# A change to a kernel

A Trainium2 kernel in raw Bass for eight cores. Each change is traced through the code before it is run; then its result is given, and at the end why.

## The inputs

From the reference program:

~~~python
D_MODEL = 1024
BATCH = 1
SEQ = 512
DEPTH = 1
PLE_DIM = 256
GRID_W = 64
ATTN_HEAD_DIM = 64
ATTN_HEADS = (D_MODEL // 2) // ATTN_HEAD_DIM
ATTN_KV_HEADS = ATTN_HEADS // 4
RET_HEAD_DIM = 128
RET_HEADS = (D_MODEL // 2) // RET_HEAD_DIM
ATTN_Q_W = ATTN_HEADS * ATTN_HEAD_DIM
ATTN_KV_W = ATTN_KV_HEADS * ATTN_HEAD_DIM
RET_W = RET_HEADS * RET_HEAD_DIM
IN_SPLITS = (ATTN_Q_W, ATTN_KV_W, ATTN_KV_W, RET_W, RET_W, RET_W, RET_W, D_MODEL, D_MODEL)
IN_W = ATTN_Q_W + 2 * ATTN_KV_W + 4 * RET_W + 2 * D_MODEL
D_FF = 4 * D_MODEL
Q_BLOCK = 128
RET_CHUNK = 128
ROPE_THETA = 10000.0
NORM_EPS = 1e-6
GN_EPS = 1e-5
kernel_name = "hybrid_gqa_retention_gated_encoder"
_drawn_inputs = setup_inputs
def setup_inputs(seed: int = 0) -> dict:
    key = jax.random.key(seed)
    ks = jax.random.split(key, 20)
    f32 = jnp.float32
    def w(k, shape, fan_in):
        return jax.random.normal(k, shape, f32) * (fan_in ** -0.5)
    def gain(k, shape):
        return 1.0 + 0.05 * jax.random.normal(k, shape, f32)
    gamma0 = 1.0 - 2.0 ** (-5.0 - jnp.arange(RET_HEADS, dtype=f32))
    logit0 = jnp.log(gamma0) - jnp.log1p(-gamma0)
    decay_logit = logit0[None, None, :] + 0.05 * jax.random.normal(ks[5], (DEPTH, 2, RET_HEADS), f32)
    return {
        "x": jax.random.normal(ks[0], (BATCH, SEQ, D_MODEL), f32),
        "p": jax.random.normal(ks[1], (DEPTH, BATCH, SEQ, PLE_DIM), f32),
        "mix_norm": gain(ks[2], (DEPTH, D_MODEL)),
        "w_in": w(ks[3], (DEPTH, D_MODEL, IN_W), D_MODEL),
        "attn_q_norm": gain(ks[4], (DEPTH, ATTN_HEAD_DIM)),
        "attn_k_norm": gain(ks[6], (DEPTH, ATTN_HEAD_DIM)),
        "ret_decay_logit": decay_logit,
        "ret_norm_gain": gain(ks[7], (DEPTH, RET_W)),
        "w_attn_o": w(ks[8], (DEPTH, ATTN_Q_W, D_MODEL), ATTN_Q_W),
        "w_ret_o": w(ks[9], (DEPTH, RET_W, D_MODEL), RET_W),
        "w_out": w(ks[10], (DEPTH, D_MODEL, D_MODEL), D_MODEL),
        "mlp_norm": gain(ks[11], (DEPTH, D_MODEL)),
        "w_up": w(ks[12], (DEPTH, D_MODEL, D_FF), D_MODEL),
        "w_down": w(ks[13], (DEPTH, D_FF, D_MODEL), D_FF),
        "ple_norm": gain(ks[14], (DEPTH, D_MODEL)),
        "w_ple_gate": w(ks[15], (DEPTH, D_MODEL, D_MODEL), D_MODEL),
        "w_ple": w(ks[16], (DEPTH, PLE_DIM, D_MODEL), PLE_DIM),
        "final_norm": gain(ks[17], (D_MODEL,)),
    }
def setup_inputs(seed=0):
    import zlib
    import numpy as np
    out = dict(_drawn_inputs(seed))
    spreads = {}
    factors = {'attn_q_norm': 8.0, 'attn_k_norm': 8.0, 'ret_norm_gain': 3.557, 'ple_norm': 27.29}
    for name, (base, spread) in spreads.items():
        noise = np.random.default_rng([zlib.crc32(name.encode()), seed]).standard_normal(out[name].shape)
        drawn = base * np.exp(spread * noise) if base else spread * noise
        out[name] = __import__('jax').numpy.asarray(drawn.astype(out[name].dtype))
    for name, factor in factors.items():
        out[name] = (out[name] * factor).astype(out[name].dtype)
    return out
~~~

## The kernel

This version passes the check below. Parts that the changes do not touch are left out, as marked.

~~~python
from contextlib import ExitStack
import numpy as np
import concourse.bass as bass
from concourse import mybir
ALU = mybir.AluOpType
ACT = mybir.ActivationFunctionType
AX = mybir.AxisListType
F32 = mybir.dt.float32
I32 = mybir.dt.int32
CORES = 8
P = 128
D = 1024
SEQ = 512
FF = 4 * D
C = 512
TOK = SEQ // CORES
NT = SEQ // P
KD = D // P
HD, NH, KV = 64, 8, 2
RHD, RH = 128, 4
GRID_W = 64
NORM_EPS, GN_EPS = 1e-6, 1e-5
SLAB = 1024
RING = 34
# ... lines 25 to 37 stand in the diff
S_UP0 = S_OUT + 8
S_UP1 = S_UP0 + 8
# ... lines 40 to 44 left out
S_DN3 = S_DN2 + 8
S_PG = S_DN3 + 8
# ... lines 47 to 52 stand in the diff
B_MLP, B_PLE, B_OFF = 0, 8, 16
B_IOTA = B_OFF + 4
# ... lines 55 to 64 left out
R_FIN = 0
R_RET = R_FIN + C
R_QG = R_RET + 2 * RHD
# ... lines 68 to 75 stand in the diff
    with ctx:
        sem = lambda name: ctx.enter_context(nc.semaphore(name))
# ... lines 78 to 109 stand in the diff
        o_t, ry_t = akv_room[:, 0:2 * P], akv_room[:, 2 * P:4 * P]
        ak_t = sb("attn_keys_turned", SEQ)[:, :]
        s_ga = ak_t
        q_t = sb("queries_turned", 4 * P)[:, :]
        mask_room = sb("masks", NT * RH * TOK)
        mask = mask_room[:, :].rearrange("p (t h n) -> p t h n", t=NT, h=RH)
# ... lines 116 to 118 left out
        xt = sb("x_own", C)[:, :]
        pa = sb("parameters_a", A_END)
        two = sb("half_sums", P)[:, :]
# ... lines 122 to 128 stand in the diff
        ms, work = small[:, 10:18], [small[:, 18 + 8 * n:26 + 8 * n] for n in range(5)]
        rs = small[:, 58:66]
        mx, nb, den, rden = (small[:, 66 + 4 * n:70 + 4 * n] for n in range(4))
        lt = small[:, 82:122].rearrange("p (a n) -> p a n", n=8)
        lg = small[:, 122:130]
        stats = small[:, 130:142].rearrange("p (a n) -> p a n", a=2)
# ... lines 135 to 140 stand in the diff
        off, iota = pb[:, B_OFF:B_IOTA], pb[:, B_IOTA:B_P]
        fin_g, ret_g = spread_rows[:, R_FIN:R_RET], spread_rows[:, R_RET:R_QG]
# ... lines 143 to 148 left out
        cos_ao, sin_ao = pb[:, B_OCA:B_OSA], pb[:, B_OSA:B_END]
        ps = [ctx.enter_context(nc.psum_tensor(f"bank{b}", [P, C], F32)) for b in range(8)]
# ... lines 151 to 165 stand in the diff
        s_qs, s_qn, s_rqr, s_rqn, s_qt, s_qte = (sem(n) for n in (
            "queries_scaled", "queries_rotated", "ret_queries_read", "ret_queries_rotated", "queries_turned",
            "queries_turned_copied"))
        s_sc, s_mx, s_exp, s_prob, s_pt, s_pte = (sem(n) for n in (
# ... lines 170 to 176 stand in the diff
        s_rgr, s_rgs = sem("ret_gate_read"), sem("ret_gate_sigmoid")
        s_ry, s_ryt, s_ryte = sem("ret_out_ready"), sem("ret_out_turned"), sem("ret_out_turned_copied")
        s_gate, s_aom, s_ple = sem("gate_sigmoids"), sem("attn_branch_gated"), sem("embedding_copied")
        s_mg, s_mt, s_mte = sem("merged_ready"), sem("merged_turned"), sem("merged_turned_copied")
        s_x1, s_x1t, s_x1te = sem("mid_ready"), sem("mid_turned"), sem("mid_turned_copied")
        s_ss1, s_sum1, s_r2 = sem("mid_squares"), sem("mid_squares_summed"), sem("mid_factor")
        s_eps = sem("epsilon_column")
        s_pg_part = [sem(f"last_slab_part{j}_landed") for j in range(2)]
        s_outa, s_x3g, s_r4 = (sem(n) for n in ("out_second_half_ready", "final_x_gained", "final_factor"))
        s_relu, s_ht, s_hte = sem("hidden_relu"), sem("hidden_turned"), sem("hidden_turned_squared")
# ... lines 187 to 194 left out
        def _(sp):
            def first_load(s):
                sp.dma_start(raw[:, s, :], one_slab(s)).then_inc(s_first[s], 16)
            def group_load(s):
                if s >= RING:
                    sp.wait_ge(s_used, s - RING + GROUP)
# ... lines 201 to 207 stand in the diff
            first_load(1)
# ... lines 209 to 211 left out
            sp.dma_start(pb[:, :], par_b).then_inc(s_pb, 16)
            for s in range(4, SLABS - GROUP, GROUP):
                group_load(s)
            for s in range(SLABS - GROUP, SLABS - 1):
                sp.wait_ge(s_used, s - RING + 1)
                sp.dma_start(raw[:, s % RING, :], one_slab(s)).then_inc(s_last[s - SLABS + GROUP], 16)
            sp.wait_ge(s_used, SLABS - RING)
            for j in range(2):
                part = slice(j * C, (j + 1) * C)
                sp.dma_start(raw[:, (SLABS - 1) % RING, part], one_slab(SLABS - 1)[:, part]).then_inc(s_pg_part[j], 16)
            sp.wait_ge(s_fin, 1)
            sp.dma_start(out[:, 0:256], xt[:, 0:256]).then_inc(s_out, 16)
# ... lines 224 to 230 stand in the diff
            def landed(s):
                if s < GROUP:
                    pe.wait_ge(s_first[s], 16)
                elif s >= SLABS - GROUP:
                    pe.wait_ge(s_last[s - SLABS + GROUP], 16)
                else:
                    pe.wait_ge(s_slab[s % RING // GROUP], 16 * (s // RING + (s % RING >= GROUP)))
            def own_slab(s, bank, lhs, first, last):
                landed(s)
                for hh in range(2):
                    m = pe.matmul(ps[bank][hh * TOK:(hh + 1) * TOK, :], lhs, raw[:, s % RING, hh * C:(hh + 1) * C],
                                  start=first, stop=last)
                m.then_inc(s_used, 1)
            def turn(bank, at, src):
                return pe.transpose(ps[bank][:, at:at + P], src, ident)
            own_h = lambda k: xg[:, k, 0:TOK]
# ... lines 247 to 318 stand in the diff
                turn(7, b * P, q_n[:, b * P:(b + 1) * P])
            pe.wait_ge(s_rqn, 1)
# ... lines 321 to 328 stand in the diff
                for v in range(KV):
# ... lines 330 to 336 stand in the diff
                    m = turn(4 + n, t * P, prob[:, n, t * P:(t + 1) * P])
# ... lines 338 to 402 stand in the diff
            for a in range(2):
                m = turn(7, a * P, y_n[:, a * P:(a + 1) * P])
# ... lines 405 to 414 left out
            def eight_slabs(s0, bank, copied):
                for n in range(KD):
                    if n in (0, 4):
# ... lines 418 to 424 stand in the diff
                for n in ks:
# ... lines 426 to 492 left out
        def _(act):
            steps = 0
            def step(ins):
                nonlocal steps
                ins.then_inc(s_act, 1)
# ... lines 498 to 550 stand in the diff
                    if p0 // 32 % 2 == 0:
                        src = part[rows, 0:CORES].unsqueeze(2)
                    else:
# ... lines 554 to 568 stand in the diff
                act.wait_ge(ready, n)
                act.activation(x_sq[:, 0:src.shape[-1]], src, ACT.Square, accum_out=ss[:, col:col + 1]).then_inc(done, 1)
            square_sum(xt, s_x1, 2, 0, s_ss1)
            for f in range(4):
                act.wait_ge(s_used, S_UP[f] + 8)
# ... lines 574 to 604 left out
        def _(dve):
            steps = 0
            def step(ins):
                nonlocal steps
                ins.then_inc(s_dve, 1)
                steps += 1
            def settle():
                dve.wait_ge(s_dve, steps)
# ... lines 613 to 631 left out
            def rsqrt_of_sum(dst, total):
# ... lines 633 to 645 left out
                step(dve.tensor_scalar(c_, a_, h2, b_, ALU.mult, ALU.add))
# ... lines 647 to 681 stand in the diff
            settle()
# ... lines 683 to 695 left out
            settle()
# ... lines 697 to 704 stand in the diff
            step(dve.tensor_tensor(r_sq, r_all, r_all, ALU.mult))
            dve.wait_ge(s_pb, 16)
            dve.wait_ge(s_gains, 2)
# ... lines 708 to 767 left out
            for a, dst in enumerate((q_1, q_2)):
# ... lines 769 to 775 stand in the diff
            for h in range(RH):
# ... lines 777 to 780 left out
                if h < RH - 1:
                    step(ins)
# ... lines 783 to 788 stand in the diff
                settle()
                if n == 0:
                    dve.wait_ge(s_qt, 1)
                dve.tensor_scalar(nb[:, n:n + 1], mx[:, n:n + 1], -(HD ** -0.5), None, ALU.mult).then_inc(s_mx, 1)
            for n in range(4):
                dve.wait_ge(s_exp, n + 1)
# ... lines 795 to 833 stand in the diff
            for a in range(2):
                step(dve.bn_stats(stats[:, a, :], y[:, a * P:(a + 1) * P]))
# ... lines 836 to 847 left out
            dve.tensor_tensor(y_n, y_n, gate_r, ALU.mult).then_inc(s_ry, 1)
# ... lines 849 to 855 stand in the diff
            for c in range(2):
                step(dve.tensor_tensor(s_gr[:, halves[c]], ps[5][:, halves[c]], s_gr[:, halves[c]], ALU.mult))
                settle()
                dve.tensor_tensor(mg[:, halves[c]], mg[:, halves[c]], s_gr[:, halves[c]], ALU.add).then_inc(s_mg, 1)
            def turned_halves(banks, gain, ready, done):
                for c in range(2):
                    dve.wait_ge(ready, c + 1)
                    blocks = slice(2 * c, 2 * c + 2)
# ... lines 864 to 866 left out
                    else:
                        ins = dve.tensor_tensor(turned[:, blocks, :, :], src,
                                                gain[:, blocks, :].unsqueeze(3).to_broadcast([P, 2, 2, TOK]), ALU.mult)
# ... lines 870 to 876 stand in the diff
            dve.wait_ge(s_sum1, 1)
            step(dve.tensor_scalar(ms[:, 0:1], ps[2][:, 0:1], 1.0 / D, NORM_EPS, ALU.mult, ALU.add))
            settle()
            dve.reciprocal(r2, ms[:, 0:1]).then_inc(s_r2, 1)
            dve.wait_ge(s_used, S_DN3 + 8)
# ... lines 882 to 913 left out
def token_order(c):
    own = np.arange(c * TOK, (c + 1) * TOK)
    return np.concatenate([own, np.arange(0, c * TOK), np.arange((c + 1) * TOK, SEQ)])
# ... lines 917 to 933 left out
def pack(w_in, w_attn_o, w_ret_o, w_out, w_up, w_down, w_ple_gate, w_ple):
    a, kv, r = NH * HD, KV * HD, RH * RHD
    ends = np.cumsum([0, a, kv, kv, r, r, r, r, D, D])
    aq, wk, wv, rq, rkw, rvw, rgw, ga, gr = (w_in[:, ends[n]:ends[n + 1]] for n in range(9))
    rows = lambda w: w.reshape(-1, P, w.shape[1])
    def several(w, n):
        k, width = w.shape[0] // P, w.shape[1]
        return w.reshape(k // n, n, P, width).transpose(0, 2, 1, 3).reshape(k // n, P, n * width)
# ... lines 942 to 944 left out
    w_attn_o = w_attn_o.reshape(KV, 2, 2, HD, D).transpose(1, 2, 0, 3, 4).reshape(a, D)
    turned = lambda w: rows(w)[K_ORDER]
    def last_gate(first, width, n, bank):
        w = turned(w_ple_gate).reshape(KD, P, 2, C)[:, :, :, first:first + width].reshape(KD // n, n, P, 2 * width)
        return w.transpose(0, 2, 1, 3).reshape(KD // n, P, 2 * n * width)
# ... lines 950 to 959 stand in the diff
    from concourse.bass_utils import run_bass_kernel_spmd
    a = {k: np.asarray(v) for k, v in inputs.items()}
    x, p = a["x"][0], a["p"][0, 0]
    blocks = lambda v: v.T.reshape(v.shape[1] // P, P, v.shape[0]).transpose(1, 0, 2)
# ... lines 964 to 966 left out
    slabs = pack(*(a[n][0] for n in ("w_in", "w_attn_o", "w_ret_o", "w_out", "w_up", "w_down", "w_ple_gate", "w_ple")))
    ident = np.eye(P, dtype=np.float32)
    par_a = np.concatenate([spread(a["ret_decay_logit"][0].reshape(-1)), columns(a["mix_norm"][0]), ident], axis=1)
    ret_g = a["ret_norm_gain"][0].reshape(2, 2, RHD).transpose(1, 0, 2).reshape(2, 2 * RHD)
# ... lines 971 to 973 left out
    for c in range(CORES):
        mine = slice(c * TOK, (c + 1) * TOK)
        off, iota, tables = shape_tables(c)
        par_b = np.concatenate([
# ... lines 978 to 984 stand in the diff
    out = nc.dram_tensor("out_x", [P, C], F32, kind="ExternalOutput").ap()
# ... lines 986 to 989 left out
~~~

## The check

Each version is built for the chip and then run in the instruction-level simulator with its race detector on. The run must end, and the outputs must be finite and agree with the reference within bounds. A version can fail by a data race, a semaphore race, a deadlock, NaN or inf, wrong values, a read of memory that it has not written, or a refusal by the build. The simulator fills memory that was never written with NaN and refuses most reads of bytes that still belong to an earlier tile.

## Change 1, to the kernel above

~~~diff
--- before.py
+++ after.py
@@ -25,13 +25,12 @@
 GROUP = 2
 S_AKV = 0
 S_Q = S_AKV + 2
-S_RV = S_Q + 8
-S_RG = S_RV + 4
+S_RK = S_Q + 8
+S_RG = S_RK + 4
 S_GA = S_RG + 4
-S_GR0 = S_GA + 8
-S_RK = S_GR0 + 4
-S_GR1 = S_RK + 4
-S_AO = S_GR1 + 4
+S_GR = S_GA + 8
+S_RV = S_GR + 8
+S_AO = S_RV + 4
 S_PLE = S_AO + 4
 S_RO = S_PLE + 2
 S_OUT = S_RO + 4
@@ -47,6 +46,7 @@
 SLABS = S_PG + 8
 PG_GROUPS = ((0, 256, 2, 5), (256, 128, 4, 1), (384, 128, 4, 7))
 S_UP, S_DN = (S_UP0, S_UP1, S_UP2, S_UP3), (S_DN0, S_DN1, S_DN2, S_DN3)
+Z_BANKS = ((5, 6), (7, 0))
 K_ORDER = [4 * hh + b for b in range(4) for hh in range(2)]
 A_DEC, A_MIX, A_ID = 0, 8, 16
 A_END = A_ID + P
@@ -68,8 +68,6 @@
 R_KG = R_QG + HD
 R_END = R_KG + HD
 WARM_UP = 10
-X_PARTS = (0, 2, 4, 6, 8)
-X_PART = [j for j in range(len(X_PARTS) - 1) for _ in range(X_PARTS[j], X_PARTS[j + 1])]
 RSQRT_FIT = (-1.46239252, 1.8235263, -1.13487417, 0.27374106)
 def build(nc, slabs, x_all, par_a, par_b, par_r, out):
     ctx = ExitStack()
@@ -78,32 +76,31 @@
         sb = lambda n, w, dt=F32: ctx.enter_context(nc.sbuf_tensor(n, [P, w], dt))
         raw = sb("raw_slabs", RING * SLAB)[:, :].rearrange("p (s n) -> p s n", s=RING)
         x_room = sb("x_all", KD * SEQ)[:, :]
-        xr = x_room.rearrange("p (k n) -> p k n", k=KD)
-        rk_t = x_room[:, 0:RH * SEQ].rearrange("p (h n) -> p h n", h=RH)
-        rv = x_room[:, RH * SEQ:2 * RH * SEQ].rearrange("p (t n) -> p t n", t=NT)
+        x_tok = x_room.rearrange("p (t n) -> p t n", t=NT)
+        rk_t = sb("ret_keys_turned", 2 * SEQ)[:, :].rearrange("p (h n) -> p h n", h=2)
         hid_t = x_room[:, 0:4 * C].rearrange("p (f b h n) -> p f b h n", f=4, b=4, h=2)
         g_room = sb("x_gained", KD * SEQ)
         xg = g_room[:, :].rearrange("p (k n) -> p k n", k=KD)
         mg = g_room[:, 0:C]
         turned = g_room[:, C:2 * C].rearrange("p (b h n) -> p b h n", b=4, h=2)
         room_a = sb("work_a", 4 * C)
-        sq = room_a[:, 0:3 * C].rearrange("p (b n) -> p b n", b=3)
-        sq_sum = room_a[:, 3 * C:4 * C]
         ak_1, ak_2, ak_n = room_a[:, 0:C], room_a[:, C:2 * C], room_a[:, 2 * C:3 * C]
-        rk_cos, rk_sin = room_a[:, 0:SEQ], room_a[:, SEQ:2 * SEQ]
+        z_t = room_a[:, :].rearrange("p (k n) -> p k n", k=KD)
         room_b = sb("work_b", 4 * C)
+        sq = room_b[:, :].rearrange("p (b n) -> p b n", b=2)
         q_s, q_1, q_2, q_n = (room_b[:, n * 256:(n + 1) * 256] for n in range(4))
         rq_1, rq_2, rq_n = (room_b[:, n * 256:(n + 1) * 256] for n in range(4, 7))
         prob = room_b[:, :].rearrange("p (n j) -> p n j", n=4)
+        rp_t = room_b[:, 0:2 * C].rearrange("p (t n) -> p t n", t=NT)
         relu = room_b[:, 0:2 * C].rearrange("p (b n) -> p b n", b=2)
         x_sq = room_b[:, 2 * C:3 * C]
         room_c = sb("work_c", 4 * C)
+        rk_cos, rk_sin = room_c[:, 0:SEQ], room_c[:, SEQ:2 * SEQ]
         p_t = room_c[:, :].rearrange("p (t v b n) -> p t v b n", t=NT, v=KV, b=2)
-        rp_t = room_c[:, 0:2 * C].rearrange("p (t n) -> p t n", t=NT)
-        y, y_n = (room_c[:, 2 * C + n * 256:2 * C + (n + 1) * 256] for n in range(2))
-        gate_r, sig_r = (room_a[:, 3 * C + n * 256:3 * C + (n + 1) * 256] for n in range(2))
+        y, y_n = (room_c[:, n * 256:(n + 1) * 256] for n in range(2))
         room_d = sb("work_d", 2 * C)
         rot_1, rot_2 = room_d[:, 0:C], room_d[:, C:2 * C]
+        gate_r, sig_r = (room_d[:, C + n * 256:C + (n + 1) * 256] for n in range(2))
         delta, e_1, e_2 = (room_d[:, n * 256:(n + 1) * 256] for n in range(3))
         akv_room = sb("attn_keys_values", NT * 256)
         akv = akv_room[:, :].rearrange("p (t n) -> p t n", t=NT)
@@ -122,7 +119,6 @@
         spread_rows = sb("spread_rows", R_END)[:, :]
         two_rows = room_d[0:2, :]
         pb = sb("parameters_b", B_END)
-        ones = sb("ones", P)[:, :]
         small = sb("small", 160)
         r_all, r_own, r_sq = small[:, 0:4], small[:, 4:5], small[:, 5:9]
         r_five = small[:, 0:5]
@@ -135,6 +131,7 @@
         mean_var = small[:, 142:146].rearrange("p (a n) -> p a n", a=2)
         ss = small[:, 146:152]
         r2, r3, r4 = small[:, 152:153], small[:, 153:154], small[:, 154:155]
+        x_ss = small[:, 155:159]
         warm_in = ak_t[:, 0:P]
         dec, mix_g, ident = pa[:, A_DEC:A_MIX], pa[:, A_MIX:A_ID], pa[:, A_ID:A_END]
         mlp_g, ple_g = (pb[:, b:b + 8].rearrange("p (b h) -> p b h", h=2) for b in (B_MLP, B_PLE))
@@ -151,15 +148,14 @@
         s_slab = [sem(f"slabs_landed{n}") for n in range(RING // GROUP)]
         s_first = [sem(f"first_slab{n}_landed") for n in range(GROUP)]
         s_last = [sem(f"last_slab{n}_landed") for n in range(GROUP - 1)]
-        s_x = [sem(f"x_part{j}_landed") for j in range(len(X_PARTS) - 1)]
+        s_x = [sem(f"x_tile{j}_landed") for j in range(NT)]
         s_pa, s_pb, s_pr = sem("parameters_a_landed"), sem("parameters_b_landed"), sem("rows_landed")
         s_spread, s_gains = sem("rows_spread"), sem("rows_spread_copied")
         s_used = sem("slab_used")
-        s_warm, s_ones = sem("warm_up_input"), sem("ones_made")
+        s_warm = sem("warm_up_input")
         s_dve, s_act = sem("vector_steps"), sem("scalar_steps")
-        s_xg, s_sq, s_acc, s_sum, s_r = (sem(n) for n in ("x_gained", "x_squares", "x_squares_added",
-                                                          "x_squares_summed", "rms_ready"))
-        s_xtp, s_xt = sem("own_x_turned"), sem("own_x_copied")
+        s_xtr, s_xg, s_sq, s_r = sem("x_turned"), sem("x_gained"), sem("x_squares"), sem("rms_ready")
+        s_xt = sem("own_x_copied")
         s_dexp, s_du = sem("decay_exponent"), sem("decay_exp_done")
         s_akv, s_akn, s_akt, s_akte = (sem(n) for n in ("keys_values_scaled", "keys_rotated", "keys_turned",
                                                         "keys_turned_copied"))
@@ -170,7 +166,7 @@
             "attn_scores", "attn_max", "attn_exponentials", "attn_probs", "attn_probs_turned",
             "attn_probs_turned_copied"))
         s_pv, s_ote = sem("attn_values_weighted"), sem("attn_out_copied")
-        s_rve = sem("ret_values_copied")
+        s_zm, s_z = sem("ret_sums_over_x"), sem("ret_sums_over_x_gained")
         s_mexp, s_mask = sem("mask_exponents"), sem("masks_ready")
         s_rkp, s_rkn, s_ktab = sem("ret_keys_read"), sem("ret_keys_rotated"), sem("ret_key_tables")
         s_st, s_rp, s_y, s_ye = (sem(n) for n in ("ret_scores", "ret_probs", "ret_values_weighted", "ret_out_scaled"))
@@ -201,7 +197,7 @@
                 sp.dma_start(raw[:, s % RING:s % RING + GROUP, :],
                              slabs[s // GROUP].rearrange("p (a n) -> p a n", a=GROUP)).then_inc(s_slab[s % RING // GROUP], 16)
             def x_load(j):
-                sp.dma_start(x_room[:, X_PARTS[j] * SEQ:X_PARTS[j + 1] * SEQ], x_all[j]).then_inc(s_x[j], 16)
+                sp.dma_start(x_tok[:, j, :], x_all[j]).then_inc(s_x[j], 16)
             x_load(0)
             first_load(0)
             x_load(1)
@@ -224,7 +220,6 @@
             sp.wait_ge(s_out, 32)
         @block.gpsimd
         def _(pool):
-            pool.memset(ones, 1.0).then_inc(s_ones, 1)
             pool.memset(ss[:, 5:6], D * NORM_EPS / 2).then_inc(s_eps, 1)
         @block.tensor
         def _(pe):
@@ -247,72 +242,67 @@
             pe.wait_ge(s_warm, 1)
             for _ in range(WARM_UP):
                 pe.matmul(ps[3][:, 0:P], warm_in, warm_in, start=True, stop=True)
-            for j in range(2):
+            def turn_x(t):
+                pe.wait_ge(s_x[t], 16)
+                for b in range(2):
+                    if t >= 2:
+                        pe.wait_ge(s_xg, 2 * (t - 2) + b + 1)
+                    for k in range(4 * b, 4 * b + 4):
+                        m = turn(2 * (t % 2) + b, k % 4 * P, x_tok[:, t, k * P:(k + 1) * P])
+                    m.then_inc(s_xtr, 1)
+            def attn_keys_values(t, j):
                 landed(S_AKV + j)
+                pe.wait_ge(s_xg, 2 * t + j + 1)
                 for kk in range(4):
                     k = 4 * j + kk
-                    pe.wait_ge(s_xg, k + 1)
-                    for t in range(NT):
-                        m = pe.matmul(ps[4 + t // 2][:, t % 2 * 256:t % 2 * 256 + 256], xg[:, k, t * P:(t + 1) * P],
-                                      raw[:, S_AKV + j, kk * 256:(kk + 1) * 256], start=k == 0 and t % 2 == 0,
-                                      stop=k == KD - 1 and t % 2 == 1, skip_group_check=True)
-                m.then_inc(s_used, 1)
+                    m = pe.matmul(ps[4 + t // 2][:, t % 2 * 256:t % 2 * 256 + 256], xg[:, k, t * P:(t + 1) * P],
+                                  raw[:, S_AKV + j, kk * 256:(kk + 1) * 256], start=k == 0 and t % 2 == 0,
+                                  stop=k == KD - 1 and t % 2 == 1, skip_group_check=True)
+                if t == NT - 1:
+                    m.then_inc(s_used, 1)
+            pe.wait_ge(s_pa, 16)
+            turn_x(0)
+            attn_keys_values(0, 0)
+            turn_x(1)
+            attn_keys_values(1, 0)
             pe.wait_ge(s_pr, 16)
-            pe.matmul(ps[0][:, :], two_rows[:, 0:P], two_rows[:, P:P + C], start=True, stop=True)
-            pe.matmul(ps[1][:, 0:R_END - C], two_rows[:, 0:P], two_rows[:, P + C:P + R_END], start=True, stop=True)\
+            pe.matmul(ps[6][:, :], two_rows[:, 0:P], two_rows[:, P:P + C], start=True, stop=True)
+            pe.matmul(ps[7][:, 0:R_END - C], two_rows[:, 0:P], two_rows[:, P + C:P + R_END], start=True, stop=True)\
               .then_inc(s_spread, 1)
-            pe.wait_ge(s_ones, 1)
-            pe.wait_ge(s_acc, KD - 1)
-            for t in range(NT):
-                pe.matmul(ps[7][:, t:t + 1], sq_sum[:, t * P:(t + 1) * P], ones[:, 0:1], start=True, stop=True)
-            for hh in range(2):
-                m = pe.matmul(ps[7][hh * TOK:(hh + 1) * TOK, 4:5], sq_sum[:, 0:TOK], ones[:, 0:1], start=True, stop=True)
-            m.then_inc(s_sum, 1)
-            pe.wait_ge(s_pa, 16)
-            for landed_x in s_x:
-                pe.wait_ge(landed_x, 16)
-            for k in range(KD):
-                hh = k // 4
-                m = pe.matmul(ps[3][hh * TOK:(hh + 1) * TOK, k % 4 * P:(k % 4 + 1) * P], xr[:, k, 0:TOK], ident,
-                              start=True, stop=True)
-            m.then_inc(s_xtp, 1)
+            attn_keys_values(0, 1)
+            attn_keys_values(1, 1)
+            turn_x(2)
+            turn_x(3)
+            attn_keys_values(2, 0)
+            attn_keys_values(2, 1)
+            attn_keys_values(3, 0)
+            attn_keys_values(3, 1)
+            pe.wait_ge(s_gains, 1)
             for k in range(KD):
                 own_slab(S_Q + k, 6, own_h(k), k == 0, k == KD - 1)
-            def all_rows_slab(s, j, emptied):
-                landed(s)
-                for kk in range(2):
-                    k = 2 * j + kk
-                    for t in range(NT):
-                        if k == 0:
-                            emptied(t)
-                        m = pe.matmul(ps[t][:, :], xg[:, k, t * P:(t + 1) * P], raw[:, s % RING, kk * C:(kk + 1) * C],
-                                      start=k == 0, stop=k == KD - 1)
-                m.then_inc(s_used, 1)
-            def rv_slab(j):
-                def emptied(t):
-                    if t < 2:
-                        pe.wait_ge(s_gains, t + 1)
-                    if t == 3:
-                        pe.wait_ge(s_xt, 1)
-                all_rows_slab(S_RV + j, j, emptied)
             def rk_slab(h):
                 s = S_RK + h
                 landed(s)
-                if h == 0:
-                    pe.wait_ge(s_rgr, 2)
-                elif h >= 2:
+                if h >= 2:
                     pe.wait_ge(s_rkp, h - 1)
                 for k in range(KD):
-                    m = pe.matmul(ps[(0, 7)[h % 2]][:, :], raw[:, s % RING, k * P:(k + 1) * P], xg[:, k, :], start=k == 0,
+                    m = pe.matmul(ps[2 + h % 2][:, :], raw[:, s % RING, k * P:(k + 1) * P], xg[:, k, :], start=k == 0,
                                   stop=k == KD - 1)
                 m.then_inc(s_used, 1)
-            rv_slab(0)
+            def ret_scores(h):
+                pe.wait_ge(s_rkn, h + 1)
+                for t in range(NT):
+                    at = h % 2 * 256 + t * TOK
+                    m = pe.matmul(ps[h // 2][:, at:at + TOK], rk_t[:, h % 2, t * P:(t + 1) * P],
+                                  q_t[:, 256 + h * TOK:256 + (h + 1) * TOK], start=True, stop=True)
+                m.then_inc(s_st, 1)
+            rk_slab(0)
+            pe.wait_ge(s_gains, 2)
             pe.wait_ge(s_akn, 1)
-            pe.wait_ge(s_r, 1)
             for t in range(NT):
                 m = turn(7, t * P, ak_n[:, t * P:(t + 1) * P])
             m.then_inc(s_akt, 1)
-            rv_slab(1)
+            rk_slab(1)
             pe.wait_ge(s_akte, 1)
             pe.wait_ge(s_qn, 1)
             for b in range(2):
@@ -321,8 +311,9 @@
             for b in range(2):
                 m = turn(7, (2 + b) * P, rq_n[:, b * P:(b + 1) * P])
             m.then_inc(s_qt, 1)
-            rv_slab(2)
+            rk_slab(2)
             pe.wait_ge(s_qte, 1)
+            ret_scores(0)
             pe.wait_ge(s_akv, NT)
             pe.wait_ge(s_rqr, 1)
             for b in range(2):
@@ -330,7 +321,9 @@
                     rows = slice(v * HD, (v + 1) * HD)
                     pe.matmul(ps[4 + 2 * b + v][:, :], q_t[rows, b * P:(b + 1) * P], ak_t[rows, :], start=True,
                               stop=True).then_inc(s_sc, 1)
-            rv_slab(3)
+            rk_slab(3)
+            ret_scores(1)
+            ret_scores(2)
             def turn_probs(n):
                 pe.wait_ge(s_prob, n + 1)
                 for t in range(NT):
@@ -338,65 +331,62 @@
                 m.then_inc(s_pt, 1)
             turn_probs(0)
             turn_probs(1)
-            pe.wait_ge(s_rve, 1)
+            pe.wait_ge(s_rkp, 3)
             for j in range(4):
                 s = S_RG + j
                 landed(s)
                 for kk in range(2):
                     for hh in range(2):
                         c0 = (2 * kk + hh) * 256
-                        m = pe.matmul(ps[0][hh * TOK:(hh + 1) * TOK, 0:256], own_h(2 * j + kk),
+                        m = pe.matmul(ps[2][hh * TOK:(hh + 1) * TOK, 0:256], own_h(2 * j + kk),
                                       raw[:, s % RING, c0:c0 + 256], start=j == 0 and kk == 0, stop=j == 3 and kk == 1)
                 m.then_inc(s_used, 1)
             turn_probs(2)
             turn_probs(3)
+            ret_scores(3)
             def gate_slabs(s0, bank, ks):
-                for n, k in enumerate(ks):
-                    own_slab(s0 + n, bank, own_h(k), k == 0, k == KD - 1)
-            pe.wait_ge(s_rve, 2)
-            gate_slabs(S_GA, 1, (0, 1, 2, 3))
+                for k in ks:
+                    own_slab(s0 + k, bank, own_h(k), k == 0, k == KD - 1)
+            pe.wait_ge(s_rkp, 4)
+            gate_slabs(S_GA, 3, (0, 1, 2, 3))
             pe.wait_ge(s_pte, 4)
             for t in range(NT):
                 for v in range(KV):
                     m = pe.matmul(ps[4][v * HD:(v + 1) * HD, 0:2 * P], akv[:, t, P + v * HD:P + (v + 1) * HD],
                                   p_t[:, t, v, :, :], start=t == 0, stop=t == NT - 1)
             m.then_inc(s_pv, 1)
-            gate_slabs(S_GA + 4, 1, (4, 5, 6, 7))
-            def ret_scores(h):
-                pe.wait_ge(s_rkn, h + 1)
-                if h >= 2:
-                    pe.wait_ge(s_rp, h - 1)
-                for t in range(NT):
-                    m = pe.matmul(ps[5 + h % 2][:, t * TOK:(t + 1) * TOK], rk_t[:, h, t * P:(t + 1) * P],
-                                  q_t[:, 256 + h * TOK:256 + (h + 1) * TOK], start=True, stop=True)
-                m.then_inc(s_st, 1)
-            def ret_values(a):
+            gate_slabs(S_GA, 3, (4, 5, 6, 7))
+            def sums_over_x(a):
                 pe.wait_ge(s_rp, 2 * a + 2)
-                for t in range(NT):
-                    for hh in range(2):
-                        h = 2 * a + hh
-                        m = pe.matmul(ps[4][hh * TOK:(hh + 1) * TOK, a * P:(a + 1) * P],
-                                      rp_t[:, t, h * TOK:(h + 1) * TOK], rv[:, t, h * P:(h + 1) * P], start=t == 0,
-                                      stop=t == NT - 1)
-                return m
-            pe.wait_ge(s_rve, 4)
-            gate_slabs(S_GR0, 2, (0, 1, 2, 3))
-            rk_slab(0)
-            rk_slab(1)
-            ret_scores(0)
-            rk_slab(2)
-            ret_scores(1)
-            rk_slab(3)
-            ret_scores(2)
+                for b in range(2):
+                    bank = ps[Z_BANKS[a][b]]
+                    for k in range(4 * b, 4 * b + 4):
+                        for t in range(NT):
+                            m = pe.matmul(bank[:, k % 4 * P:(k % 4 + 1) * P], x_tok[:, t, k * P:(k + 1) * P],
+                                          rp_t[:, t, a * P:(a + 1) * P], start=t == 0, stop=t == NT - 1)
+                    m.then_inc(s_zm, 1)
+            sums_over_x(0)
+            pe.wait_ge(s_rgr, 2)
+            gate_slabs(S_GR, 2, (0, 1, 2, 3))
+            sums_over_x(1)
+            gate_slabs(S_GR, 2, (4, 5, 6, 7))
+            pe.wait_ge(s_z, 4)
             pe.wait_ge(s_ote, 1)
-            ret_values(0)
-            gate_slabs(S_GR1, 2, (4, 5))
-            ret_scores(3)
-            gate_slabs(S_GR1 + 2, 2, (6,))
-            ret_values(1).then_inc(s_y, 1)
-            gate_slabs(S_GR1 + 3, 2, (7,))
+            for j in range(4):
+                s = S_RV + j
+                landed(s)
+                for kk in range(2):
+                    k = 2 * j + kk
+                    for a in range(2):
+                        for hh in range(2):
+                            h = 2 * a + hh
+                            c0 = kk * C + h * RHD
+                            m = pe.matmul(ps[4][hh * TOK:(hh + 1) * TOK, a * P:(a + 1) * P], z_t[:, k, h * TOK:(h + 1) * TOK],
+                                          raw[:, s % RING, c0:c0 + RHD], start=k == 0 and a == 0,
+                                          stop=k == KD - 1 and a == 1, skip_group_check=True)
+                m.then_inc(s_used, 1)
             for k in range(4):
-                own_slab(S_AO + k, 3, o_t[:, k * TOK:(k + 1) * TOK], k == 0, k == 3)
+                own_slab(S_AO + k, 1, o_t[:, k * TOK:(k + 1) * TOK], k == 0, k == 3)
             for k in range(2):
                 own_slab(S_PLE + k, 6, p_own[:, k, :], k == 0, k == 1)
             pe.wait_ge(s_ry, 1)
@@ -418,7 +408,6 @@
                         pe.wait_ge(copied, 1 + n // 4)
                     own_slab(s0 + n, bank, turned[:, n // 2, n % 2, :], n == 0, n == KD - 1)
             turn_halves(mg, (7, 1), s_mg, s_mt)
-            pe.wait_ge(s_rgr, 2)
             eight_slabs(S_OUT, 0, s_mte)
             turn_halves(xt, (7, 1), s_x1, s_x1t)
             def up(f, bank, ks):
@@ -498,53 +487,22 @@
                 steps += 1
             act.dma_start(pa[:, :], par_a).then_inc(s_pa, 16)
             act.dma_start(two_rows[:, 0:P + R_END], par_r).then_inc(s_pr, 16)
-            for k in range(KD):
-                act.wait_ge(s_x[X_PART[k]], 16)
-                if k >= 3:
-                    act.wait_ge(s_acc, max(1, k - 3))
-                act.activation(sq[:, k % 3, :], xr[:, k, :], ACT.Square).then_inc(s_sq, 1)
+            for t in range(NT):
+                act.wait_ge(s_x[t], 16)
+                if t >= 2:
+                    act.wait_ge(s_sq, t - 1)
+                act.activation(sq[:, t % 2, :], x_tok[:, t, :], ACT.Square, accum_out=x_ss[:, t:t + 1]).then_inc(s_sq, 1)
             act.wait_ge(s_dexp, 1)
             act.activation(lt[:, 1, :], lt[:, 0, :], ACT.Exp).then_inc(s_du, 1)
             act.wait_ge(s_spread, 1)
-            act.copy(spread_rows[:, 0:C], ps[0][:, :]).then_inc(s_gains, 1)
-            act.copy(spread_rows[:, C:R_END], ps[1][:, 0:R_END - C]).then_inc(s_gains, 1)
-            act.wait_ge(s_xtp, 1)
-            act.copy(xt, ps[3][:, :]).then_inc(s_xt, 1)
+            act.copy(spread_rows[:, 0:C], ps[6][:, :]).then_inc(s_gains, 1)
+            act.copy(spread_rows[:, C:R_END], ps[7][:, 0:R_END - C]).then_inc(s_gains, 1)
             act.wait_ge(s_r, 1)
             act.wait_ge(s_used, S_AKV + 2)
             for t in range(NT):
                 act.activation(akv[:, t, :], ps[4 + t // 2][:, t % 2 * 256:t % 2 * 256 + 256], ACT.Copy,
                                scale=r_all[:, t:t + 1]).then_inc(s_akv, 1)
-            act.wait_ge(s_used, S_Q + 8)
-            act.activation(q_s, ps[6][:, 0:256], ACT.Copy, scale=r_own).then_inc(s_qs, 1)
-            act.wait_ge(s_akt, 1)
-            act.copy(ak_t, ps[7][:, :]).then_inc(s_akte, 1)
-            act.wait_ge(s_qt, 1)
-            act.copy(q_t, ps[7][:, :]).then_inc(s_qte, 1)
-            for n in range(4):
-                act.wait_ge(s_mx, n + 1)
-                act.activation(prob[:, n, :], ps[4 + n][:, :], ACT.Exp, bias=nb[:, n:n + 1], scale=HD ** -0.5,
-                               accum_out=den[:, n:n + 1]).then_inc(s_exp, 1)
-            act.wait_ge(s_mexp, 1)
-            act.activation(mask, mask, ACT.Exp).then_inc(s_mask, 1)
-            act.wait_ge(s_used, S_RV + 4)
-            for t in range(NT):
-                act.copy(rv[:, t, :], ps[t][:, :]).then_inc(s_rve, 1)
-            def turned_probs(n):
-                act.wait_ge(s_pt, n + 1)
-                act.copy(p_t[:, :, n % 2, n // 2, :], ps[4 + n][:, :].rearrange("p (t n) -> p t n", t=NT))\
-                   .then_inc(s_pte, 1)
-            turned_probs(0)
-            turned_probs(1)
-            act.wait_ge(s_mask, 1)
-            for t in range(NT):
-                act.activation(mask[:, t, :, :], mask[:, t, :, :], ACT.Copy, scale=r_sq[:, t:t + 1]).then_inc(s_mask, 1)
-            act.wait_ge(s_used, S_RG + 4)
-            act.activation(sig_r, ps[0][:, 0:256], ACT.Sigmoid, scale=r_own).then_inc(s_rgr, 1)
-            turned_probs(2)
-            turned_probs(3)
             act.wait_ge(s_pb, 16)
-            act.wait_ge(s_akt, 1)
             for full, part in ((rk_cos, key_cos), (rk_sin, key_sin)):
                 for p0 in range(0, P, 32):
                     rows = slice(p0, p0 + 32)
@@ -554,15 +512,42 @@
                         src = part[rows, :].unsqueeze(1)
                     act.copy(full[rows, :].rearrange("p (b n) -> p b n", b=CORES),
                              src.to_broadcast([32, CORES, TOK])).then_inc(s_ktab, 1)
+            act.wait_ge(s_used, S_Q + 8)
+            act.activation(q_s, ps[6][:, 0:256], ACT.Copy, scale=r_own).then_inc(s_qs, 1)
+            act.wait_ge(s_akt, 1)
+            act.copy(ak_t, ps[7][:, :]).then_inc(s_akte, 1)
+            for hh in range(2):
+                act.copy(xt[hh * TOK:(hh + 1) * TOK, :], x_tok[0:TOK, 0, hh * C:(hh + 1) * C]).then_inc(s_xt, 1)
+            act.wait_ge(s_qt, 1)
+            act.copy(q_t, ps[7][:, :]).then_inc(s_qte, 1)
+            for n in range(4):
+                act.wait_ge(s_mx, n + 1)
+                act.activation(prob[:, n, :], ps[4 + n][:, :], ACT.Exp, bias=nb[:, n:n + 1], scale=HD ** -0.5,
+                               accum_out=den[:, n:n + 1]).then_inc(s_exp, 1)
+            act.wait_ge(s_mexp, 1)
+            act.activation(mask, mask, ACT.Exp).then_inc(s_mask, 1)
+            act.wait_ge(s_mask, 1)
+            for t in range(NT):
+                act.activation(mask[:, t, :, :], mask[:, t, :, :], ACT.Copy, scale=r_sq[:, t:t + 1]).then_inc(s_mask, 1)
+            def turned_probs(n):
+                act.wait_ge(s_pt, n + 1)
+                act.copy(p_t[:, :, n % 2, n // 2, :], ps[4 + n][:, :].rearrange("p (t n) -> p t n", t=NT))\
+                   .then_inc(s_pte, 1)
+            act.wait_ge(s_rkn, 4)
+            turned_probs(0)
+            turned_probs(1)
+            act.wait_ge(s_used, S_RG + 4)
+            act.activation(sig_r, ps[2][:, 0:256], ACT.Sigmoid, scale=r_own).then_inc(s_rgr, 1)
+            turned_probs(2)
+            turned_probs(3)
             act.wait_ge(s_pv, 1)
             act.copy(o_t, ps[4][:, 0:256]).then_inc(s_ote, 1)
             act.wait_ge(s_used, S_GA + 8)
-            act.activation(s_ga, ps[1][:, :], ACT.Sigmoid, scale=r_own).then_inc(s_gate, 1)
-            act.wait_ge(s_used, S_GR1 + 4)
+            act.activation(s_ga, ps[3][:, :], ACT.Sigmoid, scale=r_own).then_inc(s_gate, 1)
+            act.wait_ge(s_used, S_GR + 8)
             act.activation(s_gr, ps[2][:, :], ACT.Sigmoid, scale=r_own).then_inc(s_gate, 1)
             act.wait_ge(s_ryt, 1)
             act.copy(ry_t, ps[7][:, 0:256]).then_inc(s_ryte, 1)
-            act.wait_ge(s_rkn, 4)
             act.wait_ge(s_used, S_PLE + 2)
             act.copy(ple, ps[6][:, :]).then_inc(s_ple, 1)
             def square_sum(src, ready, n, col, done):
@@ -647,35 +632,19 @@
                 settle()
                 return dve.tensor_scalar(dst, c_, u, y_s, ALU.mult, ALU.add)
             dve.memset(warm_in, 0.0).then_inc(s_warm, 1)
-            def gained(k):
-                dve.wait_ge(s_x[X_PART[k]], 16)
-                dve.tensor_scalar(xg[:, k, :], xr[:, k, :], mix_g[:, k:k + 1], None, ALU.mult).then_inc(s_xg, 1)
-            def add_squares(k):
-                if k == 1:
-                    dve.wait_ge(s_sq, 1)
-                else:
-                    dve.wait_ge(s_acc, k - 1)
-                dve.wait_ge(s_sq, k + 1)
-                dve.tensor_tensor(sq_sum, sq[:, 0, :] if k == 1 else sq_sum, sq[:, k % 3, :], ALU.add).then_inc(s_acc, 1)
+            by_column = lambda b: mix_g[:, 4 * b:4 * b + 4].unsqueeze(2).to_broadcast([P, 4, P])
+            by_block = lambda bank: bank[:, :].rearrange("p (k n) -> p k n", k=4)
+            def gained(t):
+                for b in range(2):
+                    dve.wait_ge(s_xtr, 2 * t + b + 1)
+                    dve.tensor_tensor(xg[:, 4 * b:4 * b + 4, t * P:(t + 1) * P], by_block(ps[2 * (t % 2) + b]), by_column(b),
+                                      ALU.mult).then_inc(s_xg, 1)
             dve.wait_ge(s_pa, 16)
-            gained(0)
-            gained(1)
-            gained(2)
-            add_squares(1)
-            gained(3)
-            add_squares(2)
-            gained(4)
-            add_squares(3)
-            gained(5)
-            add_squares(4)
-            gained(6)
-            add_squares(5)
-            gained(7)
             step(dve.tensor_scalar(lt[:, 2, :], dec, -1.0, None, ALU.mult))
             settle()
             dve.tensor_tensor(lt[:, 0, :], dec, lt[:, 2, :], ALU.min).then_inc(s_dexp, 1)
-            add_squares(6)
-            add_squares(7)
+            for t in range(NT):
+                gained(t)
             dve.wait_ge(s_du, 1)
             u_, w_, s_, q_ = lt[:, 1, :], lt[:, 2, :], lt[:, 3, :], lt[:, 4, :]
             step(dve.tensor_scalar(w_, u_, 2.0, None, ALU.add))
@@ -697,8 +666,11 @@
             step(dve.scalar_tensor_tensor(lg, q_, -2.0, w_, ALU.mult, ALU.add))
             settle()
             step(dve.tensor_scalar(lg[:, 4:8], lg[:, 4:8], -1.0, None, ALU.mult))
-            dve.wait_ge(s_sum, 1)
-            step(dve.tensor_scalar(ms[:, 0:5], ps[7][:, 0:5], 1.0 / D, NORM_EPS, ALU.mult, ALU.add))
+            dve.wait_ge(s_sq, NT)
+            step(dve.tensor_scalar(ms[:, 0:4], x_ss, 1.0 / D, NORM_EPS, ALU.mult, ALU.add))
+            for hh in range(2):
+                step(dve.tensor_scalar(ms[hh * TOK:(hh + 1) * TOK, 4:5], x_ss[0:TOK, 0:1], 1.0 / D, NORM_EPS, ALU.mult,
+                                       ALU.add))
             settle()
             rsqrt(r_five, ms[:, 0:5]).then_inc(s_r, 1)
             dve.wait_ge(s_r, 1)
@@ -769,7 +741,26 @@
                 step(dve.tensor_tensor(parts(dst), parts(q_n), over8(q_tab[:, a, :], 4), ALU.mult))
             settle()
             rotated(q_n, q_1, q_2, 4, 32).then_inc(s_qn, 1)
+            def rotate_keys(h):
+                dve.wait_ge(s_used, S_RK + h + 1)
+                if h == 0:
+                    dve.wait_ge(s_ktab, 8)
+                else:
+                    dve.wait_ge(s_rkn, h)
+                if h == 1:
+                    dve.wait_ge(s_mexp, 1)
+                if h >= 2:
+                    dve.wait_ge(s_st, h - 1)
+                bank = ps[2 + h % 2]
+                step(dve.tensor_tensor(rot_1, bank[:, :], rk_cos, ALU.mult))
+                step(dve.tensor_tensor(rot_2[HD:P, :], bank[0:HD, :], rk_sin[0:HD, :], ALU.mult))
+                dve.tensor_tensor(rot_2[0:HD, :], bank[HD:P, :], rk_sin[HD:P, :], ALU.mult).then_inc(s_rkp, 1)
+                dve.wait_ge(s_rkp, h + 1)
+                settle()
+                dve.tensor_tensor(rk_t[:, h % 2, :], rot_1, rot_2, ALU.add).then_inc(s_rkn, 1)
+            rotate_keys(0)
             own_tile = lambda ap: ap.rearrange("p (t n) -> p t n", t=NT)
+            dve.wait_ge(s_rkn, 1)
             for t in range(NT):
                 step(dve.tensor_scalar(own_tile(delta)[:, t, :], iota, off[:, t:t + 1], None, ALU.add))
             settle()
@@ -783,6 +774,8 @@
                     settle()
                 else:
                     ins.then_inc(s_mexp, 1)
+            rotate_keys(1)
+            rotate_keys(2)
             for n in range(4):
                 dve.wait_ge(s_sc, n + 1)
                 step(dve.tensor_reduce(mx[:, n:n + 1], ps[4 + n][:, :], AX.X, ALU.max))
@@ -795,39 +788,26 @@
                 step(dve.reciprocal(rden[:, n:n + 1], den[:, n:n + 1]))
                 settle()
                 dve.tensor_scalar(prob[:, n, :], prob[:, n, :], rden[:, n:n + 1], None, ALU.mult).then_inc(s_prob, 1)
+            rotate_keys(3)
             dve.wait_ge(s_rgr, 1)
-            dve.scalar_tensor_tensor(gate_r, ps[0][:, 0:256], r_own, ret_g, ALU.mult, ALU.mult).then_inc(s_rgr, 1)
+            dve.scalar_tensor_tensor(gate_r, ps[2][:, 0:256], r_own, ret_g, ALU.mult, ALU.mult).then_inc(s_rgr, 1)
             dve.wait_ge(s_rgr, 2)
             step(dve.tensor_tensor(gate_r, gate_r, sig_r, ALU.mult))
-            def rotate_keys(h):
-                dve.wait_ge(s_used, S_RK + h + 1)
-                if h == 0:
-                    dve.wait_ge(s_ktab, 8)
-                else:
-                    dve.wait_ge(s_rkn, h)
-                bank = ps[(0, 7)[h % 2]]
-                step(dve.tensor_tensor(rot_1, bank[:, :], rk_cos, ALU.mult))
-                step(dve.tensor_tensor(rot_2[HD:P, :], bank[0:HD, :], rk_sin[0:HD, :], ALU.mult))
-                dve.tensor_tensor(rot_2[0:HD, :], bank[HD:P, :], rk_sin[HD:P, :], ALU.mult).then_inc(s_rkp, 1)
-                dve.wait_ge(s_rkp, h + 1)
-                settle()
-                dve.tensor_tensor(rk_t[:, h, :], rot_1, rot_2, ALU.add).then_inc(s_rkn, 1)
             def masked_scores(h):
-                dve.wait_ge(s_st, h + 1)
+                dve.wait_ge(s_st, h // 2 * 2 + 2)
                 if h == 0:
                     dve.wait_ge(s_mask, 1 + NT)
-                    dve.wait_ge(s_pv, 1)
+                    dve.wait_ge(s_pt, 4)
                 dve.tensor_tensor(rp_t[:, :, h * TOK:(h + 1) * TOK],
-                                  ps[5 + h % 2][:, 0:256].rearrange("p (t n) -> p t n", t=NT), mask[:, :, h, :],
-                                  ALU.mult).then_inc(s_rp, 1)
-            rotate_keys(0)
-            rotate_keys(1)
-            masked_scores(0)
-            rotate_keys(2)
-            masked_scores(1)
-            rotate_keys(3)
-            masked_scores(2)
-            masked_scores(3)
+                                  ps[h // 2][:, h % 2 * 256:h % 2 * 256 + 256].rearrange("p (t n) -> p t n", t=NT),
+                                  mask[:, :, h, :], ALU.mult).then_inc(s_rp, 1)
+            for h in range(RH):
+                masked_scores(h)
+            for a in range(2):
+                for b in range(2):
+                    dve.wait_ge(s_zm, 2 * a + b + 1)
+                    dve.tensor_tensor(z_t[:, 4 * b:4 * b + 4, a * P:(a + 1) * P], by_block(ps[Z_BANKS[a][b]]), by_column(b),
+                                      ALU.mult).then_inc(s_z, 1)
             dve.wait_ge(s_y, 1)
             dve.tensor_scalar(y, ps[4][:, 0:256], r_own, RHD ** -0.5, ALU.mult, ALU.mult).then_inc(s_ye, 1)
             dve.wait_ge(s_ye, 1)
@@ -849,7 +829,7 @@
             halves = (slice(0, 256), slice(256, 512))
             dve.wait_ge(s_gate, 1)
             dve.wait_ge(s_used, S_AO + 4)
-            dve.tensor_tensor(mg, ps[3][:, :], s_ga, ALU.mult).then_inc(s_aom, 1)
+            dve.tensor_tensor(mg, ps[1][:, :], s_ga, ALU.mult).then_inc(s_aom, 1)
             dve.wait_ge(s_gate, 2)
             dve.wait_ge(s_used, S_RO + 4)
             dve.wait_ge(s_aom, 1)
@@ -870,7 +850,7 @@
                     ins.then_inc(done, 1)
             turned_halves((7, 1), None, s_mt, s_mte)
             dve.wait_ge(s_used, S_OUT + 8)
-            dve.wait_ge(s_xt, 1)
+            dve.wait_ge(s_xt, 2)
             for c in range(2):
                 dve.tensor_tensor(xt[:, halves[c]], xt[:, halves[c]], ps[0][:, halves[c]], ALU.add).then_inc(s_x1, 1)
             turned_halves((7, 1), mlp_g, s_x1t, s_x1te)
@@ -950,10 +930,10 @@
     up = lambda f: turned(w_up[:, f * D:(f + 1) * D])
     down = lambda f: turned(w_down[f * D:(f + 1) * D])
     return np.concatenate([
-        several(np.concatenate([wk, wv], axis=1), 4), rows(q), several(rvw, 2),
+        several(np.concatenate([wk, wv], axis=1), 4), rows(q),
+        rkw.reshape(KD, P, RH, RHD).transpose(2, 1, 0, 3).reshape(RH, P, KD * RHD),
         several(by_half(rgw).reshape(D, r), 2), rows(ga),
-        rows(gr)[:4], rkw.reshape(KD, P, RH, RHD).transpose(2, 1, 0, 3).reshape(RH, P, KD * RHD),
-        rows(gr)[4:], rows(w_attn_o), rows(w_ple), rows(w_ret_o),
+        rows(gr), several(rvw, 2), rows(w_attn_o), rows(w_ple), rows(w_ret_o),
         turned(w_out), up(0), up(1), down(0), up(2), down(1), up(3), down(2), down(3),
         *(last_gate(*g) for g in PG_GROUPS)])
 def kernel(**inputs):
@@ -978,7 +958,7 @@
             *(columns(a[n][0])[:, K_ORDER] for n in ("mlp_norm", "ple_norm")), off, iota,
             blocks(p[mine]).reshape(P, -1), *tables], axis=1)
         in_maps.append({f"in_{k}": np.ascontiguousarray(v, dtype=np.float32) for k, v in {
-            "slabs": slabs.reshape(-1, GROUP, P, SLAB).transpose(0, 2, 1, 3).reshape(-1, P, GROUP * SLAB), "x_all": blocks(x[token_order(c)]).reshape(P, KD // 2, 2 * SEQ).transpose(1, 0, 2),
+            "slabs": slabs.reshape(-1, GROUP, P, SLAB).transpose(0, 2, 1, 3).reshape(-1, P, GROUP * SLAB), "x_all": x[token_order(c)].reshape(NT, P, D),
             "par_a": par_a, "par_b": par_b, "par_r": par_r}.items()})
     nc = bass.Bass("TRN2", target_bir_lowering=False, dynamic_dma_scratch_size=1024)
     dram = lambda n: nc.dram_tensor(f"in_{n}", in_maps[0][f"in_{n}"].shape, F32, kind="ExternalInput").ap()
~~~

### Trace

1. Hunks in order.
- Slab constants: RK=10, RG=14, GA=18, GR=26, RV=34, AO=38. `Z_BANKS` is added and `X_PARTS` removed.
- Buffers: `x_tok` views `x_room`; `rk_t` is a new two-slot buffer; `rv` is gone; `z_t` is in room_a; `sq` and `rp_t` are in room_b; `rk_cos`, `rk_sin`, `y` are in room_c; `gate_r`, `sig_r` are in room_d; `ones` is gone; `x_ss` is small[155:159].
- Semaphores: `s_xtr`, `s_zm`, `s_z` are added; `s_ones`, `s_acc`, `s_sum`, `s_xtp`, `s_rve` are removed.
- SP: `x_load` per token tile. Pool: one memset removed.
- PE: `turn_x`, `attn_keys_values`, spread in banks 6/7, `rk_slab` in 2/3, `ret_scores` in 0/1, RG in 2, GA in 3, `sums_over_x`, GR in 2, RV into bank 4, AO in bank 1; one `s_rgr` wait removed before OUT.
- ACT: squares with accumulator, tables moved earlier, `xt` copied from `x_tok`.
- DVE: `gained(t)`, sums from `x_ss`, `rotate_keys` moved, `masked_scores`, `z_t` products.
- Host: packing order and `x_all` layout.

2. Do x tiles and gained tiles hand over correctly? `turn_x(0)` waits s_x[0] and s_pa, fills banks 0,1 and raises s_xtr to 1,2. `gained(0)` waits 1 then 2 and raises s_xg to 1,2. `turn_x(2)` refills bank 0 after s_xg≥1 and bank 1 after ≥2. `turn_x(3)` waits 3 and 4 for banks 2,3. `attn_keys_values(3, 1)` waits s_xg≥8. Each bank's reader is covered.

3. Accumulation in banks 4/5: the start flag is set only for k=0 at t=0 and t=2. Tile 1 starts in bank 4 with cleared bits and overwrites; no second start falls in the bank before (0,1) and (1,1) finish. Correct sums. s_used reaches 2 only at t=3.

4. Spread: banks 6,7 are copied out by ACT (s_gains 1,2). Q into bank 6 waits s_gains≥1; turned keys into bank 7 wait s_gains≥2. ACT gets there through s_dexp, which DVE raises before its gained loop, and s_spread, for which PE needs from ACT only the two loads (s_pa, s_pr) that ACT issues before any wait. No cycle here.

5. Room_b: `sq` halves are 1024 wide. Squares 2 and 3 wait s_sq 1 and 2. `q_s` is written by ACT after s_r, which DVE raises after s_sq≥4, so those writes have finished. `rp_t` covers prob 0 and 1; `masked_scores(0)` waits s_pt≥4, so PE has read every prob.

6. DVE statistics: `ms[64:128, 4:5]` comes from `x_ss[0:64, 0:1]`. It has one tensor input, so the two-input quadrant hazard in the Trainium skill's VectorE page does not arise. Own tokens are tile 0, rows 0 to 63, so values match. ACT's `xt` halves come from the same rows and DVE waits s_xt≥2.

7. Room_c: ACT's eight table copies raise s_ktab to 8 (two tables, four quadrants). They are overwritten by `p_t` only after `act.wait_ge(s_rkn, 4)`, when all four rotations are done. Room_d: `two_rows` was read by PE before any RK slab. `rotate_keys(1)` waits s_mexp≥1 before reusing the room of `delta`. `gate_r` sits on rot_2; DVE waits s_rgr≥1, which ACT raises behind its own s_rkn≥4, and `sig_r` has the same cover.

8. Ret keys: rotate(0) needs s_used≥11 and gives s_rkn 1. rk_slab(2) refills bank 2 after s_rkp≥1, rk_slab(3) bank 3 after ≥2. rotate(2) refills slot 0 after s_st≥1; PE issues `ret_scores(0)` before the attention scores, so this is reachable. rotate(3) waits s_st≥2, from `ret_scores(1)`. RG into bank 2 waits s_rkp≥3; GA into bank 3 waits 4.

9. Could two heads' scores in one bank meet a DVE read? Heads 0,1 share bank 0, and `masked_scores` waits s_st≥2 for both and ≥4 for heads 2,3. PE has left the bank by then. Closed.

10. Sums over x: for a=0, banks 5,6 were last read by ACT, covered by s_pte≥4. For a=1, bank 0 was last read by masked_scores(1), covered by s_rp≥4. s_zm runs 1,2,3,4; DVE's four waits match and give s_z 1 to 4. `z_t` lies over ak_1 to ak_n, long since turned. GR into bank 2 waits s_rgr≥2.

11. RV loop: PE waits s_z≥4 and s_ote≥1, then s=34..37. For each, kk, a and hh write bank 4; start at k=0, a=0 clears each half's quadrants once, and a=1 overwrites fresh columns. s_used goes 34→38, which is in slab order. The increment at the end of each trip is only `m.then_inc(s_used, 1)`.

12. Who now tells DVE that bank 4 is complete? After the z products DVE runs `dve.wait_ge(s_y, 1)`, an unchanged line, then reads `ps[4][:, 0:256]`. The only printed increment of s_y was `ret_values(1).then_inc(s_y, 1)`, and it is removed together with `ret_values`. Neither the RV loop nor the AO slabs or PLE slabs raise it. The PE range from there to `pe.wait_ge(s_ry, 1)` is fully printed.

13. Could an unseen line raise it? On PE, anything unseen comes after `pe.wait_ge(s_ry, 1)`. s_ry is raised by DVE at `dve.tensor_tensor(y_n, ...)`, which lies behind the s_y wait. ACT next stops at `act.wait_ge(s_ryt, 1)`, fed by PE's turn after that same wait; its unseen part comes later. Pool is printed whole. SP's loads wait on s_used, which stalls. So s_y stays 0: DVE waits on s_y, PE on s_ry, ACT on s_ryt, SP on s_used or s_fin.

14. Space: `rk_t` adds 4096 bytes and `ones` frees 512. The width of `pb` and lines 116 to 118 are not printed, so the total cannot be formed. Slab packing matches: RK after Q, whole GR, then RV in pairs. `x_all` gives [4, 128, 1024], one tile per load.

15. Ranking: steps 2 to 11 leave no race or uninitialised read before the retention output. The s_y wait has no increment on any schedule, so the run is expected to stop there for ever. The remaining risk is an SBUF total that cannot be summed. The forecast is a deadlock at `dve.wait_ge(s_y, 1)`.

Verdict before the run: it deadlocks (chance of passing: 2 in 100).

### Result

The version deadlocked.

~~~text
DeadlockException: Deadlock detected!
simulate(): machine quiescent with 5 timeline(s) still parked — deadlock:
  Core 0: DVE is stuck at I-1348 (EventSemaphore, just before kernel.py:812): ret_values_weighted (Sem167) is 0 and must be >= 1. Nothing found on this core adds to it.
  Core 0: PL is stuck at I-1484 (EventSemaphore, just after kernel.py:223): barrier_Pool_Activation_PE_DVE_SP_gather (Sem96) is 0 and must be >= 4. ACT I-1475 (Drain, just after kernel.py:588) would add 1, but comes 47 instructions after I-1035, where ACT is stuck; 3 more instructions would add to it.
  Core 0: PE is stuck at I-602 (EventSemaphore, just before kernel.py:240): ret_out_ready (Sem171) is 0 and must be >= 1. DVE I-1378 (TensorTensor, kernel.py:828) would add 1, but comes 30 instructions after I-1348, where DVE is stuck.
  Core 0: ACT is stuck at I-1035 (EventSemaphore, just before kernel.py:550): ret_out_turned (Sem172) is 0 and must be >= 1. PE I-604 (Matmult, kernel.py:240) would add 1, but comes 2 instructions after I-602, where PE is stuck.
  Core 0: SP is stuck at I-113 (EventSemaphore, just before kernel.py:197): slab_used (Sem129) is 44 and must be >= 46. PE I-608 (Matmult, kernel.py:236) would add 1, but comes 6 instructions after I-602, where PE is stuck; 83 more instructions would add to it.
~~~

## Trying a fix

Step 12 found it: DVE's I-1348 waits for ret_values_weighted (`s_y`, Sem167) to reach 1, and nothing adds to it. PE already counts the last RV matmul on `s_used` as `S_RV + 4`, 38; its present 44 shows that DVE can wait for that instead.

~~~diff
--- before.py
+++ after.py
@@ -809,5 +809,5 @@
                     dve.tensor_tensor(z_t[:, 4 * b:4 * b + 4, a * P:(a + 1) * P], by_block(ps[Z_BANKS[a][b]]), by_column(b),
                                       ALU.mult).then_inc(s_z, 1)
-            dve.wait_ge(s_y, 1)
+            dve.wait_ge(s_used, S_RV + 4)
             dve.tensor_scalar(y, ps[4][:, 0:256], r_own, RHD ** -0.5, ALU.mult, ALU.mult).then_inc(s_ye, 1)
             dve.wait_ge(s_ye, 1)
~~~

The fourth RV trip raises `s_used` to 38 with its last write of bank 4, behind all earlier PE increments, so DVE reads complete sums. That releases `s_ry`, then `s_ryt`. No buffer or increment is added, and later increments come from the same in-order PE. The remaining risk is a fault in the tail that the deadlock hid, such as a conflict over a room named on a left-out line. Chance of passing: 88 in 100.

The patched version passed the check.

The run confirms that a wait on `s_used` at `S_RV + 4` frees the retention output and that no second fault stood behind it in the simulator; the patched version was not run on a chip. The patch cures the fault. It gives up no overlap and no part of the change, and adds no order beyond the result that DVE reads. `s_y` stays declared but unused; dropping its name would be tidying.

## Why change 1 failed

The rule comes from the code: a wait for 1 on a semaphore that nothing increments never ends. Before the change, `ret_values(1).then_inc(s_y, 1)` met this same wait. The Trainium skill's PSUM page adds that matmuls complete in program order and that an increment attached to one fires at its completion, so the new wait finds bank 4 finished. A chip would hang on the failing version too (not run).

The trace in hindsight. Step 12 decided it, and the slab counts recount: 34 after GR, 38 after RV, 42 after AO, 44 after PLE.

Step 13 looks for an increment in unseen lines of PE, ACT, Pool and SP but not in the vector engine's own left-out lines before the wait. The message closes that gap. Step 10 names bank 0's cover but not bank 7's, which the same `pe.wait_ge(s_pte, 4)` gives. Step 14 left the SBUF total open; the version was built and simulated, so it fits. The patched version keeps every other line of the change and passed, which agrees with steps 2 to 11.

To carry over. When a change replaces the block that produces a result in raw Bass, list every semaphore the removed block incremented, and check that each wait left on any engine still has increments that can reach its count.
